# A change to a kernel

A Trainium2 kernel in Tile for eight cores. Each change is traced through the code before it is run; then its result is given, and at the end why.

## The inputs

From the reference program:

~~~python
D_MODEL = 1024
BATCH = 1
SEQ = 2048
DEPTH = 1
HEAD_DIM = 64
N_ATTN_HEADS = 8
N_KV_HEADS = 2
N_GMLP_GROUPS = 8
GMLP_GROUP_DIM = 64
ATTN_WIDTH = N_ATTN_HEADS * HEAD_DIM
KV_WIDTH = N_KV_HEADS * HEAD_DIM
GMLP_WIDTH = N_GMLP_GROUPS * GMLP_GROUP_DIM
MIX_WIDTH = ATTN_WIDTH + GMLP_WIDTH
IN_WIDTH = ATTN_WIDTH + 2 * KV_WIDTH + 2 * GMLP_WIDTH
WINDOW = 128
BLOCK = 128
CHUNK = 128
N_BUCKETS = 32
MAX_DISTANCE = 128
D_FF = -(-8 * D_MODEL // (3 * 256)) * 256
ALPHA = (2 * DEPTH) ** 0.25
BETA = (8 * DEPTH) ** -0.25
LN_EPS = 1e-5
NEG_INF = -1e30
kernel_name = "hymba_gmlp_swa_sink_deepnorm_adaln"
_first_inputs = setup_float32
_narrow_inputs = setup_float32
~~~

The reference program's inputs, by name, type and shape, before any split over the cores:

~~~text
x: bfloat16 [1, 2048, 1024]
c: bfloat16 [1, 1024]
rel_bias: bfloat16 [32, 8]
w_ada: bfloat16 [1, 1024, 6144]
b_ada: bfloat16 [1, 6144]
w_in: bfloat16 [1, 1024, 1792]
b_in: bfloat16 [1, 1792]
attn_sinks: bfloat16 [1, 8]
gmlp_ln_g: bfloat16 [1, 512]
gmlp_ln_b: bfloat16 [1, 512]
gmlp_w_s: bfloat16 [1, 8, 128, 128]
gmlp_b_s: bfloat16 [1, 8, 128]
attn_out_g: bfloat16 [1, 512]
gmlp_out_g: bfloat16 [1, 512]
w_out: bfloat16 [1, 1024, 1024]
ln1_g: bfloat16 [1, 1024]
ln1_b: bfloat16 [1, 1024]
w_gate_up: bfloat16 [1, 1024, 5632]
w_down: bfloat16 [1, 2816, 1024]
ln2_g: bfloat16 [1, 1024]
ln2_b: bfloat16 [1, 1024]
~~~

## The kernel

This version passes the check below.

~~~python
import math
import numpy as np
import ml_dtypes
import concourse.bass as bass
import concourse.tile as tile
from concourse import mybir
BF = mybir.dt.bfloat16
F32 = mybir.dt.float32
ALU = mybir.AluOpType
ACT = mybir.ActivationFunctionType
AX = mybir.AxisListType
D = 1024
KC = 8
FF = 2816
NF = 22
ALPHA = 2.0 ** 0.25
EPS = 1e-5
NEG = -1e30
GROUPS = [list(range(8))]
CORES = ("core_a", "core_b", "hbm")
def input_shard_spec():
    return {"c": (None, CORES), "w_ada": (None, CORES, None)}
def _bucket(n):
    n = np.maximum(np.asarray(n), 0)
    nf = np.maximum(n, 16).astype(np.float32)
    large = 16 + (np.log(nf / np.float32(16)) / math.log(8.0) * 16).astype(np.int32)
    large = np.minimum(large, 31)
    return np.where(n < 16, n, large)
def _consts():
    bf = ml_dtypes.bfloat16
    sq = np.zeros((128, 256), np.float32)
    sq[:, 0:128] = np.eye(128)
    sq[:, 128:256] = np.triu(np.ones((128, 128)))
    small = np.zeros((36, 384 + 512 + 4 + 512), np.float32)
    for k in range(384):
        d = k - 127
        small[_bucket(d) if 0 <= d < 128 else 32, k] = 1.0
    for g in range(8):
        small[g, 384 + g * 64 : 384 + (g + 1) * 64] = 1.0
    for r in range(36):
        small[r, 896 + r % 4] = 1.0
        small[r, 900 + (r % 4) * 128 : 900 + (r % 4 + 1) * 128] = 1.0
    halo = np.zeros((8, 1), np.float32)
    halo[0, 0] = NEG
    return sq.astype(bf), small.astype(bf), halo
def kernel(tc, ins, outs):
    nc = tc.nc
    out = outs[0]
    sq_np, small_np, halo_np = _consts()
    sq_d = nc.inline_tensor(sq_np, name="csq")
    small_d = nc.inline_tensor(small_np, name="csmall")
    halo_d = nc.inline_tensor(halo_np, name="chalo")
    def row(name, lo=0, n=None):
        a = ins[name][0:1, :]
        return a if n is None else a[:, lo : lo + n]
    def dap(name, off, ap):
        return bass.AP(ins[name], off, ap)
    SYNC = mybir.DependencyInfo(mybir.DependencyClass.Sync, mybir.DependencyReason.DATA)
    def after(inst, gate):
        tc.add_manual_dep(inst.ins, gate.ins.name, SYNC, reason="load order")
        return inst
    bulk = []
    def load(dst, src, gate=None, depth=3):
        d = nc.sync.dma_start(out=dst, in_=src)
        if gate is not None:
            after(d, gate)
        elif len(bulk) >= depth:
            after(d, bulk[-depth])
        bulk.append(d)
        return d
    with (
        tc.tile_pool(name="pers", bufs=1) as pp,
        tc.tile_pool(name="wg", bufs=8) as pwg,
        tc.tile_pool(name="wo", bufs=1) as pwo,
        tc.tile_pool(name="zz", bufs=2) as pz,
        tc.tile_pool(name="sm", bufs=2) as psm,
        tc.tile_pool(name="ps", bufs=8, space=bass.MemoryType.PSUM) as pps,
        tc.tile_pool(name="dr", bufs=1, space=bass.MemoryType.DRAM) as pdr,
        tc.manual_schedule(),
    ):
        def bank(dt=F32, n=None, name="bank"):
            return pps.tile([128, n or (512 if dt == F32 else 1024)], dt, name=name, tag="bank")
        early = tc.tile_pool(name="early", bufs=1)
        pe_ = early.__enter__()
        cT = pp.tile([128, 1], BF, name="cT")
        nc.sync.dma_start(out=cT[:], in_=dap("c", 0, [[1, 128], [1, 1]]))
        wadaA = pwg.tile([128, 2048], BF, name="wadaA", tag="wgu")
        nc.sync.dma_start(out=wadaA[:], in_=ins["w_ada"][0, :, 0:2048])
        sq = pp.tile([128, 256], BF, name="sq")
        nc.scalar.dma_start(out=sq[:], in_=sq_d[:, :])
        ident = sq[:, 0:128]
        triu = sq[:, 128:256]
        small = pp.tile([36, 1412], BF, name="small")
        nc.scalar.dma_start(out=small[:], in_=small_d[:, :])
        sc = pp.tile([128, 1], BF, name="sc")
        nc.scalar.activation(sc[:], cT[:], ACT.Silu)
        pid = nc.sync.partition_id()
        own = pid * 256
        prev = ((pid + 7) % 8) * 256 + 128
        x = pp.tile([128, 2, 1024], BF, name="x")
        xh = pe_.tile([128, 1024], BF, name="xh")
        nc.sync.dma_start(out=x[:], in_=ins["x"][0, bass.ds(own, 256), :].rearrange("(b p) d -> p b d", p=128))
        nc.sync.dma_start(out=xh[:], in_=ins["x"][0, bass.ds(prev, 128), :])
        recvA = pp.tile([36, 512], BF, name="recvA")
        recvB = pp.tile([36, 2, 512], BF, name="recvB")
        nc.sync.dma_start(out=recvA[32:36, :], in_=dap("b_ada", 0, [[512, 4], [1, 512]]))
        ws = pwg.tile([128, 8, 128], BF, name="ws", tag="wgu")
        rel = pp.tile([33, 8], BF, name="rel")
        ones = pp.tile([1, 128], BF, name="ones")
        mhalf = pp.tile([128, 8], F32, name="mhalf")
        scr = pp.tile([128, 32], BF, name="scr")
        nc.vector.memset(rel[32:33, :], NEG)
        nc.vector.memset(ones[:], 1.0)
        nc.vector.memset(mhalf[:], -0.5)
        nc.sync.dma_start(out=rel[0:32, :], in_=ins["rel_bias"][:, :])
        brow = pp.tile([1, 1152], BF, name="brow")
        nc.sync.dma_start(out=brow[:], in_=row("b_in", 640, 1152))
        nc.vector.tensor_copy(scr[:], sc[:].to_broadcast([128, 32]))
        def ada_mm(src):
            p = bank(name="ada")
            for j in range(4):
                nc.tensor.matmul(p[32 * j : 32 * j + 32, :], scr[:], src[:, 512 * j : 512 * j + 512],
                                 start=True, stop=True, tile_position=(0, 32 * j))
            return p
        modA = pe_.tile([128, 512], BF, name="modA")
        p = ada_mm(wadaA)
        gateA = nc.vector.tensor_copy(modA[:], p[:])
        with tc.collective(replica_groups=GROUPS, shared_outs=[recvA[0:32, :]], sems=1) as cc:
            (s0,) = cc.sems
            inc = cc.remote_dma_broadcast_einops(recvA[0:32, :], modA[0:128:32, :], remote_sem=s0,
                                                 repeat="R j f -> S (R j) f")
            cc.wait_inc(s0, inc, acquire=[recvA[0:32, :]])
        winv = ins["w_in"][0].rearrange("(k p) n -> p k n", p=128)
        win = pe_.tile([128, KC, 1792], BF, name="win")
        wqr = pwg.tile([128, KC, 512], BF, name="wqr", tag="wgu")
        wadaB = pwg.tile([128, 2, 2048], BF, name="wadaB", tag="wgu")
        wo = pwo.tile([128, KC, 1024], BF, name="wo", tag="wo")
        H0, H1 = slice(0, 4), slice(4, 8)
        load(win[:, H0, 1280:1792], winv[:, H0, 1280:1792], gate=gateA)
        load(win[:, H1, 1280:1792], winv[:, H1, 1280:1792])
        nc.sync.dma_start(out=ws[:], in_=ins["gmlp_w_s"][0].rearrange("g t s -> t g s"))
        load(win[:, H0, 768:1280], winv[:, H0, 768:1280])
        load(win[:, H1, 768:1280], winv[:, H1, 768:1280])
        hT = pe_.tile([128, KC, 384], BF, name="hT")
        for b in (1, 2, 0):
            p = bank(BF, name="xTp")
            src = xh if b == 0 else x[:, b - 1, :]
            for k in range(KC):
                nc.tensor.transpose(p[:, k * 128 : (k + 1) * 128], src[:, k * 128 : (k + 1) * 128], ident)
            dst = hT[:, :, b * 128 : (b + 1) * 128]
            pv3 = p[:].rearrange("p (k t) -> p k t", k=KC)
            if b == 2:
                nc.scalar.activation(dst, pv3, ACT.Copy)
            else:
                nc.vector.tensor_copy(dst, pv3)
        pb = bank(name="pbias")
        nc.tensor.matmul(pb[0:8, 0:384], rel[:], small[0:33, 0:384], start=True, stop=True)
        eb = pp.tile([8, 384], BF, name="eb")
        nc.scalar.activation(eb[:], pb[0:8, 0:384], ACT.Copy)
        edr = pdr.tile([8, 384], BF, name="edr")
        nc.sync.dma_start(out=edr[:], in_=eb[:])
        load(win[:, :, 512:768], winv[:, :, 512:768])
        hmask = pp.tile([128, 1], F32, name="hmask")
        nc.sync.dma_start(out=hmask[:], in_=halo_d[bass.ds(pid, 1), :].to_broadcast([128, 1]))
        sink = pp.tile([128, 8], BF, name="sink")
        nc.sync.dma_start(out=sink[:], in_=dap("attn_sinks", 0, [[0, 128], [1, 8]]))
        bq = pp.tile([128, 5], BF, name="bq")
        nc.sync.dma_start(out=bq[0:64, 0:4], in_=dap("b_in", 0, [[1, 64], [64, 4]]))
        nc.sync.dma_start(out=bq[64:128, 0:4], in_=dap("b_in", 256, [[1, 64], [64, 4]]))
        nc.sync.dma_start(out=bq[:, 4:5], in_=dap("b_in", 512, [[1, 128], [1, 1]]))
        bias = pe_.tile([128, 8, 256], BF, name="bias")
        edr_ap = edr[:]
        nc.sync.dma_start(out=bias[:], in_=bass.AP(edr_ap.tensor, edr_ap.offset, [[1, 128], [384, 8], [1, 256]]))
        lng = pp.tile([128, 2, 512], BF, name="lng")
        nc.sync.dma_start(out=lng[:, 0, :], in_=dap("gmlp_ln_g", 0, [[0, 128], [1, 512]]))
        nc.sync.dma_start(out=lng[:, 1, :], in_=dap("gmlp_ln_b", 0, [[0, 128], [1, 512]]))
        bs = pp.tile([8, 128], BF, name="bs")
        nc.sync.dma_start(out=bs[:], in_=ins["gmlp_b_s"][0])
        wadaBv = ins["w_ada"][0, :, 2048:6144].rearrange("p (s n) -> p s n", s=2)
        load(wadaB[:, 0, :], wadaBv[:, 0, :])
        load(wadaB[:, 1, :], wadaBv[:, 1, :])
        nc.sync.dma_start(out=recvB[32:36, :, :], in_=dap("b_ada", 2048, [[512, 4], [2048, 2], [1, 512]]))
        load(wqr[:, H0, :], winv[:, H0, 0:512])
        load(wqr[:, H1, :], winv[:, H1, 0:512])
        og = pp.tile([128, 8], BF, name="og")
        nc.sync.dma_start(out=og[:, 0:4], in_=dap("attn_out_g", 0, [[1, 128], [128, 4]]))
        nc.sync.dma_start(out=og[:, 4:8], in_=dap("gmlp_out_g", 0, [[1, 128], [128, 4]]))
        wov = ins["w_out"][0].rearrange("(k p) n -> p k n", p=128)
        for k in (4, 6, 0, 2):
            load(wo[:, k : k + 2, :], wov[:, k : k + 2, :])
        l1c = pp.tile([128, 2, 8], BF, name="l1c")
        nc.sync.dma_start(out=l1c[:, 0, :], in_=dap("ln1_g", 0, [[1, 128], [128, 8]]))
        nc.sync.dma_start(out=l1c[:, 1, :], in_=dap("ln1_b", 0, [[1, 128], [128, 8]]))
        wguv = ins["w_gate_up"][0].rearrange("(k p) n -> p k n", p=128)
        wgu = []
        def load_wgu(pool, g, **kw):
            t = pool.tile([128, KC, 512], BF, name=f"wgu{g}", **kw)
            load(t[:, :, 0:256], wguv[:, :, g * 256 : (g + 1) * 256])
            load(t[:, :, 256:512], wguv[:, :, FF + g * 256 : FF + (g + 1) * 256])
            wgu.append(t)
        lnb = {}
        def load_rows(*names):
            for nm in names:
                lnb[nm] = pp.tile([128, 1024], BF, name="bc_" + nm)
                nc.sync.dma_start(out=lnb[nm][:], in_=dap(nm, 0, [[0, 128], [1, 1024]]))
        for g in range(8):
            load_wgu(pwg, g, tag="wgu")
            if g == 3:
                load_rows("ln1_g", "ln1_b")
        load_rows("ln2_g", "ln2_b")
        pm = bank(name="pmA")
        pmv = pm[:, 0:16].rearrange("p (i j) -> p i j", i=4)
        for i in range(4):
            nc.tensor.matmul(pmv[:, i, :], recvA[:, i * 128 : (i + 1) * 128], small[0:36, 896:900], start=True, stop=True)
        mA = pp.tile([128, 16], F32, name="mA")
        pmr = pm[:, 0:16].rearrange("p (i j) -> p j i", i=4)
        mAv = mA[:].rearrange("p (j i) -> p j i", j=4)
        nc.vector.tensor_copy(mAv[:, 0:2, :], pmr[:, 0:2, :])
        nc.vector.tensor_scalar(mAv[:, 2:4, :], pmr[:, 2:4, :], 1.0, None, ALU.add)
        for k in range(KC):
            if k % 3 == 2:
                nc.scalar.activation(hT[:, k, :], hT[:, k, :], ACT.Identity, scale=mA[:, 8 + k : 9 + k], bias=mA[:, k : k + 1])
            else:
                nc.vector.tensor_scalar(hT[:, k, :], hT[:, k, :], mA[:, 8 + k : 9 + k], mA[:, k : k + 1], ALU.mult, ALU.add)
        def rsqrt(dst, src, scale, eps=EPS):
            n = src.shape[-1]
            t = psm.tile([128, 8], F32, name="rs", tag="rs")
            nc.vector.tensor_scalar(t[:, 0:n], src, scale, eps, ALU.mult, ALU.add)
            nc.gpsimd.tensor_tensor(dst, t[:, 0:n], mhalf[:, 0:n], ALU.pow)
        def proj_g(b, what):
            p = bank(name="pg")
            lo = 768 + what * 512
            for k in range(KC):
                nc.tensor.matmul(p[:], hT[:, k, 128 + b * 128 : 256 + b * 128], win[:, k, lo : lo + 512],
                                 start=(k == 0), stop=False)
            nc.tensor.matmul(p[:], ones[:], brow[:, 128 + what * 512 : 640 + what * 512], start=False, stop=True)
            t = pe_.tile([128, 512], BF, name=f"gel{b}{what}")
            nc.scalar.activation(t[:], p[:], ACT.Gelu_apprx_tanh)
            return t
        def g3(t):
            return t[:].rearrange("p (g c) -> p g c", g=8)
        def bc64(t):
            return t[:].unsqueeze(2).to_broadcast([128, 8, 64])
        def gmlp_norm(b, gv):
            gsum = psm.tile([128, 8], F32, name="gsum", tag="gsum")
            nc.vector.tensor_reduce(gsum[:], g3(gv), AX.X, ALU.add)
            mean = psm.tile([128, 8], F32, name="mean", tag="mean")
            nc.vector.tensor_scalar(mean[:], gsum[:], 1.0 / 64, None, ALU.mult)
            vn = pe_.tile([128, 512], BF, name=f"vn{b}")
            nc.vector.tensor_tensor(g3(vn), g3(gv), bc64(mean), ALU.subtract)
            sqv = pe_.tile([128, 512], BF, name=f"sqv{b}", tag="sqv")
            nc.vector.tensor_tensor(sqv[:], vn[:], vn[:], ALU.mult)
            gvar = psm.tile([128, 8], F32, name="gvar", tag="gvar")
            nc.vector.tensor_reduce(gvar[:], g3(sqv), AX.X, ALU.add)
            grs = psm.tile([128, 8], F32, name="grs", tag="grs")
            rsqrt(grs[:], gvar[:], 1.0 / 64)
            return vn, grs
        def gmlp_affine(vn, grs):
            nc.vector.tensor_tensor(g3(vn), g3(vn), bc64(grs), ALU.mult)
            nc.vector.tensor_tensor(vn[:], vn[:], lng[:, 0, :], ALU.mult)
            nc.vector.tensor_tensor(vn[:], vn[:], lng[:, 1, :], ALU.add)
        vb = [proj_g(0, 1), proj_g(1, 1)]
        wsT = pe_.tile([128, 8, 128], BF, name="wsT")
        p = bank(BF, name="wsp")
        for g in range(8):
            nc.tensor.transpose(p[:, g * 128 : (g + 1) * 128], ws[:, g, :], ident)
        nc.vector.tensor_tensor(wsT[:], p[:].rearrange("p (g t) -> p g t", g=8),
                                triu.unsqueeze(1).to_broadcast([128, 8, 128]), ALU.mult)
        ub = [proj_g(0, 0), proj_g(1, 0)]
        vg = [gmlp_norm(b, vb[b]) for b in range(2)]
        modB = pe_.tile([128, 2, 512], BF, name="modB")
        pB = [ada_mm(wadaB[:, s, :]) for s in range(2)]
        for s in range(2):
            nc.scalar.activation(modB[:, s, :], pB[s][:], ACT.Copy)
        with tc.collective(replica_groups=GROUPS, shared_outs=[recvB[0:32]], sems=1) as cc:
            (s0,) = cc.sems
            inc = cc.remote_dma_broadcast_einops(recvB[0:32], modB[0:128:32], remote_sem=s0,
                                                 repeat="R j s f -> S (R j) s f")
            cc.wait_inc(s0, inc, acquire=[recvB[0:32]])
        nsink = pp.tile([128, 8], F32, name="nsink")
        bqf = pp.tile([128, 5], F32, name="bqf")
        ogf = pp.tile([128, 8], F32, name="ogf")
        nc.vector.tensor_copy(bqf[:], bq[:])
        nc.vector.tensor_scalar(nsink[:].rearrange("p (i g u) -> p g i u", g=2, i=2),
                                sink[:].rearrange("p (g i u) -> p g i u", g=2, i=2), -1.0, None, ALU.mult)
        kT = pe_.tile([128, 384], BF, name="kT")
        p = bank(name="pk")
        for k in range(KC):
            nc.tensor.matmul(p[:, 0:384], win[:, k, 512:640], hT[:, k, :], start=(k == 0), stop=(k == KC - 1))
        nc.scalar.activation(kT[:], p[:, 0:384], ACT.Identity, bias=bqf[:, 4:5])
        v = pe_.tile([128, 3, 128], BF, name="v")
        p = bank(name="pv")
        for b in range(3):
            pv_ = p[:, b * 128 : (b + 1) * 128]
            for k in range(KC):
                nc.tensor.matmul(pv_, hT[:, k, b * 128 : (b + 1) * 128], win[:, k, 640:768], start=(k == 0), stop=False)
            nc.tensor.matmul(pv_, ones[:], brow[:, 0:128], start=False, stop=True)
        nc.scalar.activation(v[:], p[:, 0:384].rearrange("p (b c) -> p b c", b=3), ACT.Identity)
        gmlp_affine(*vg[0])
        for kh in range(2):
            for g in range(2):
                ks = slice(kh * 4, kh * 4 + 4)
                nc.vector.tensor_copy(
                    win[:, ks, 0:512].rearrange("p k (i g d) -> p k i g d", i=4, g=2)[:, :, :, g, :],
                    wqr[:, ks, g * 256 : (g + 1) * 256].rearrange("p k (i d) -> p k i d", i=4))
        qT = pe_.tile([128, 4, 256], BF, name="qT")
        def proj_q(i):
            p = bank(name="pq")
            for k in range(KC):
                nc.tensor.matmul(p[:, 0:256], win[:, k, i * 128 : (i + 1) * 128], hT[:, k, 128:384], start=(k == 0), stop=(k == KC - 1))
            nc.vector.tensor_scalar(qT[:, i, :], p[:, 0:256], bqf[:, i : i + 1], 0.125, ALU.add, ALU.mult)
        gbc = pp.tile([128, 2, 1024], BF, name="gbc")
        def gate_rows(w, s, j0):
            for h in range(2):
                p = bank(name="pgb")
                nc.tensor.matmul(p[:], small[0:36, 900 + (j0 + h) * 128 : 1028 + (j0 + h) * 128], recvB[:, s, :],
                                 start=True, stop=True)
                nc.scalar.activation(gbc[:, w, h * 512 : (h + 1) * 512], p[:], ACT.Copy, scale=1.0 / ALPHA)
        def fold(eng, k):
            eng.tensor_tensor(wo[:, k, :], wo[:, k, :], gbc[:, 0, :], ALU.mult)
        def columns2():
            pm = bank(name="pmB")
            pmv = pm[:, 0:32].rearrange("p (s i j) -> p s i j", s=2, i=4)
            for s in range(2):
                for i in range(4):
                    nc.tensor.matmul(pmv[:, s, i, :], recvB[:, s, i * 128 : (i + 1) * 128], small[0:36, 896:900], start=True, stop=True)
            mB = pp.tile([128, 16], F32, name="mB")
            pmr = pm[:, 0:32].rearrange("p (s i j) -> p s j i", s=2, i=4)
            nc.vector.tensor_copy(mB[:, 0:8].rearrange("p (j i) -> p j i", j=2), pmr[:, 0, 2:4, :])
            nc.vector.tensor_scalar(mB[:, 8:16].rearrange("p (j i) -> p j i", j=2), pmr[:, 1, 0:2, :], 1.0, None, ALU.add)
            ab = pp.tile([128, 2, 8], F32, name="ab")
            nc.vector.tensor_tensor(ab[:, 0, :], l1c[:, 0, :], mB[:, 8:16], ALU.mult)
            nc.vector.tensor_tensor(ab[:, 1, :], l1c[:, 1, :], mB[:, 8:16], ALU.mult)
            nc.vector.tensor_tensor(ab[:, 1, :], ab[:, 1, :], mB[:, 0:8], ALU.add)
            return ab
        att = [dict(), dict()]
        def qk(b, i2):
            a = att[b]
            pts = a[i2] = [bank(name="lgA"), bank(name="lgB")]
            for u in range(2):
                i = i2 * 2 + u
                for half in range(2):
                    lo = 64 * half
                    nc.tensor.matmul(pts[half][:, u * 256 : (u + 1) * 256], qT[lo : lo + 64, i, b * 128 : (b + 1) * 128],
                                     kT[lo : lo + 64, b * 128 : b * 128 + 256], start=True, stop=True,
                                     tile_position=(lo, 0))
        def softmax_group(b, i2):
            a = att[b]
            pts = a[i2]
            if i2 == 0:
                for nm in ("rmax", "negm", "den"):
                    a[nm] = psm.tile([128, 8], F32, name=nm, tag=nm)
                a["P"] = pe_.tile([128, 8, 256], BF, name=f"P{b}")
            rmax, negm, den, P = a["rmax"], a["negm"], a["den"], a["P"]
            bt = bias0 if b == 0 else bias
            for half in range(2):
                for u in range(2):
                    h, n = i2 * 2 + u + 4 * half, i2 * 4 + half * 2 + u
                    sl = pts[half][:, u * 256 : (u + 1) * 256]
                    nc.vector.tensor_tensor_reduce(sl, sl, bt[:, h, ::-1], 1.0, NEG, ALU.add, ALU.max, rmax[:, n : n + 1])
            ns = slice(i2 * 4, i2 * 4 + 4)
            nc.vector.scalar_tensor_tensor(negm[:, ns], rmax[:, ns], -1.0, nsink[:, ns], ALU.mult, ALU.min)
            for half in range(2):
                for u in range(2):
                    h, n = i2 * 2 + u + 4 * half, i2 * 4 + half * 2 + u
                    nc.scalar.activation(P[:, h, :], pts[half][:, u * 256 : (u + 1) * 256], ACT.Exp,
                                         bias=negm[:, n : n + 1], accum_out=den[:, n : n + 1])
        def softmax_end(b):
            a = att[b]
            es = psm.tile([128, 8], F32, name="es", tag="es")
            nc.vector.tensor_tensor(es[:], a["negm"][:], nsink[:], ALU.subtract)
            nc.scalar.activation(es[:], es[:], ACT.Exp)
            nc.vector.tensor_tensor(a["den"][:], a["den"][:], es[:], ALU.add)
            a["rinv"] = psm.tile([128, 8], F32, name="rinv", tag="rinv")
            rv = a["rinv"][:].rearrange("p (g i u) -> p g i u", g=2, i=2)
            dv = a["den"][:].rearrange("p (i g u) -> p g i u", g=2, i=2)
            nc.vector.reciprocal(rv, dv)
        ORDER = [0, 1, 4, 5, 2, 3, 6, 7]
        def p_transpose(b, q4):
            a = att[b]
            if q4 == 0:
                a["PT"] = pe_.tile([128, 8, 2, 128], BF, name=f"PT{b}", tag="PT")
            p = bank(BF, name="ptp")
            for n, h in enumerate(ORDER[q4 * 4 : q4 * 4 + 4]):
                for half in range(2):
                    o = (n * 2 + half) * 128
                    nc.tensor.transpose(p[:, o : o + 128], a["P"][:, h, half * 128 : (half + 1) * 128], ident)
            dst = a["PT"][:, q4 * 4 : q4 * 4 + 4].rearrange("p a b c -> p (a b c)")
            if q4 == 0:
                nc.vector.tensor_copy(dst, p[:])
            else:
                nc.scalar.activation(dst, p[:], ACT.Copy)
        def pv(b):
            a = att[b]
            po = bank(name="po")
            for n, h in enumerate(ORDER):
                for half in range(2):
                    nc.tensor.matmul(po[:, h * 64 : (h + 1) * 64], a["PT"][:, n, half, :],
                                     v[:, b + half, (h // 4) * 64 : (h // 4) * 64 + 64], start=(half == 0), stop=(half == 1))
            at = pe_.tile([128, 512], BF, name=f"at{b}", tag="at")
            nc.vector.tensor_tensor(g3(at), po[:].rearrange("p (h d) -> p h d", h=8), bc64(a["rinv"]), ALU.mult)
            return at
        mT = [pe_.tile([128, KC, 128], BF, name=f"mT{b}") for b in range(2)]
        junk = pe_.tile([128, 512], BF, name="junk")
        def rms_of(w, t):
            ssq = psm.tile([128, 1], F32, name="ssq", tag=f"ssq{w}")
            nc.scalar.activation(junk[:], t[:], ACT.Square, accum_out=ssq[:])
            rms = psm.tile([128, 1], F32, name="rms", tag=f"rms{w}")
            rsqrt(rms[:], ssq[:], 1.0 / 512)
            return rms
        def mix_T(b, w, t, rms):
            nc.vector.tensor_scalar(t[:], t[:], rms[:], None, ALU.mult)
            p = bank(BF, name="mtp")
            for k in range(4):
                nc.tensor.transpose(p[:, k * 128 : (k + 1) * 128], t[:, k * 128 : (k + 1) * 128], ident)
            for k in range(4):
                kk = w * 4 + k
                if k % 2:
                    nc.scalar.activation(mT[b][:, kk, :], p[:, k * 128 : (k + 1) * 128], ACT.Copy, scale=ogf[:, kk : kk + 1])
                else:
                    nc.vector.tensor_scalar(mT[b][:, kk, :], p[:, k * 128 : (k + 1) * 128], ogf[:, kk : kk + 1], None, ALU.mult)
        def gmlp_mix(b):
            vn = vg[b][0]
            pg = bank(name="pmix")
            nc.tensor.matmul(pg[:], bs[:], small[0:8, 384:896], start=True, stop=True, skip_group_check=True)
            for g in range(8):
                nc.tensor.matmul(pg[:, g * 64 : (g + 1) * 64], wsT[:, g, :], vn[:, g * 64 : (g + 1) * 64],
                                 start=False, stop=True, skip_group_check=True)
            return pg
        def gate(b, pg):
            gm = pe_.tile([128, 512], BF, name=f"gm{b}", tag="gm")
            nc.vector.tensor_tensor(gm[:], pg[:], ub[b][:], ALU.mult)
            return gm
        h2T = pp.tile([128, KC, 256], BF, name="h2T")
        x1 = x
        def normalize(pz2, dst):
            st = psm.tile([128, 2, 6], F32, name="st", tag="st")
            for h in range(2):
                nc.vector.bn_stats(st[:, h, :], pz2[h][:])
            mv = psm.tile([128, 2], F32, name="mv", tag="mv")
            nc.vector.bn_aggr(mv[:], st[:].rearrange("p a b -> p (a b)"))
            rstd = psm.tile([128, 1], F32, name="rstd", tag="rstd")
            rsqrt(rstd[:], mv[:, 1:2], 1.0, EPS / ALPHA ** 2)
            nmr = psm.tile([128, 1], F32, name="nmr", tag="nmr")
            nc.vector.scalar_tensor_tensor(nmr[:], mv[:, 0:1], -1.0, rstd[:], ALU.mult, ALU.mult)
            nc.scalar.activation(dst[:, 0:512], pz2[0][:], ACT.Identity, scale=rstd[:], bias=nmr[:])
            nc.vector.tensor_scalar(dst[:, 512:1024], pz2[1][:], mv[:, 0:1], rstd[:], ALU.subtract, ALU.mult)
        def outproj(b, ks, pz2, start, stop):
            for h in range(2):
                hs = slice(h * 512, (h + 1) * 512)
                if start:
                    nc.tensor.matmul(pz2[h][:], ident, x[:, b, hs], start=True, stop=False)
                for k in ks:
                    nc.tensor.matmul(pz2[h][:], mT[b][:, k, :], wo[:, k, hs], start=False, stop=stop and k == ks[-1])
        def ln1(b, pz2):
            n1 = pz.tile([128, 1024], BF, name="n1", tag="n1")
            normalize(pz2, n1)
            return n1
        def ln1_T(b, n1):
            p = bank(BF, name="h2p")
            for k in range(KC):
                nc.tensor.transpose(p[:, k * 128 : (k + 1) * 128], n1[:, k * 128 : (k + 1) * 128], ident)
            for k in range(KC):
                dst = h2T[:, k, b * 128 : (b + 1) * 128]
                srcp = p[:, k * 128 : (k + 1) * 128]
                if k % 2:
                    nc.scalar.activation(dst, srcp, ACT.Identity, bias=ab[:, 1, k : k + 1], scale=ab[:, 0, k : k + 1])
                else:
                    nc.vector.tensor_scalar(dst, srcp, ab[:, 0, k : k + 1], ab[:, 1, k : k + 1], ALU.mult, ALU.add)
            nc.gpsimd.tensor_tensor(x1[:, b, :], n1[:], lnb["ln1_g"][:], ALU.mult)
            nc.gpsimd.tensor_tensor(x1[:, b, :], x1[:, b, :], lnb["ln1_b"][:], ALU.add)
        GM, AT = (4, 5, 6, 7), (0, 1, 2, 3)
        proj_q(0)
        bias0 = pe_.tile([128, 8, 256], BF, name="bias0")
        nc.vector.tensor_scalar(bias0[:, :, 128:256], bias[:, :, 128:256], hmask[:], None, ALU.add)
        nc.vector.tensor_copy(bias0[:, :, 0:128], bias[:, :, 0:128])
        proj_q(1)
        gate_rows(0, 0, 0)
        gmlp_affine(*vg[1])
        proj_q(2)
        nc.vector.tensor_copy(ogf[:], og[:])
        fold(nc.gpsimd, 6)
        proj_q(3)
        fold(nc.vector, 4)
        qk(0, 0)
        qk(0, 1)
        pg0 = gmlp_mix(0)
        pg1 = gmlp_mix(1)
        softmax_group(0, 0)
        gm0 = gate(0, pg0)
        rms0 = rms_of(1, gm0)
        fold(nc.gpsimd, 7)
        softmax_group(0, 1)
        mix_T(0, 1, gm0, rms0)
        gm1 = gate(1, pg1)
        rms1 = rms_of(1, gm1)
        fold(nc.gpsimd, 2)
        fold(nc.vector, 5)
        qk(1, 0)
        softmax_end(0)
        softmax_group(1, 0)
        mix_T(1, 1, gm1, rms1)
        z0 = [bank(name=f"z0{h}") for h in range(2)]
        outproj(0, GM, z0, True, False)
        p_transpose(0, 0)
        p_transpose(0, 1)
        qk(1, 1)
        fold(nc.vector, 0)
        at0 = pv(0)
        rmsa0 = rms_of(0, at0)
        fold(nc.gpsimd, 3)
        softmax_group(1, 1)
        z1 = [bank(name=f"z1{h}") for h in range(2)]
        outproj(1, GM, z1, True, False)
        fold(nc.vector, 1)
        mix_T(0, 0, at0, rmsa0)
        softmax_end(1)
        p_transpose(1, 0)
        p_transpose(1, 1)
        outproj(0, AT, z0, False, True)
        at1 = pv(1)
        rmsa1 = rms_of(0, at1)
        gate_rows(1, 1, 2)
        ab = columns2()
        n10 = ln1(0, z0)
        mix_T(1, 0, at1, rmsa1)
        outproj(1, AT, z1, False, True)
        ln1_T(0, n10)
        n11 = ln1(1, z1)
        early.__exit__(None, None, None)
        with tc.tile_pool(name="late", bufs=1, reuse_waits="tile") as pl:
            for g in range(8, 11):
                load_wgu(pl, g)
            wd = pl.tile([128, NF, 1024], BF, name="wd")
            wdv = ins["w_down"][0].rearrange("(f p) n -> p f n", p=128)
            for f in range(0, NF, 2):
                load(wd[:, f : f + 2, :], wdv[:, f : f + 2, :])
            actT = pl.tile([128, NF, 256], BF, name="actT")
            def ffn(f, lo, hi):
                n = hi - lo
                t = wgu[f // 2]
                o = (f % 2) * 128
                p = bank(name="pgu")
                for w in range(2):
                    for k in range(KC):
                        nc.tensor.matmul(p[:, w * n : (w + 1) * n], t[:, k, w * 256 + o : w * 256 + o + 128],
                                         h2T[:, k, lo:hi], start=(k == 0), stop=(k == KC - 1))
                sg = psm.tile([128, 256], BF, name="sg", tag="sg")
                nc.scalar.activation(sg[:, 0:n], p[:, 0:n], ACT.Silu)
                nc.vector.tensor_tensor(actT[:, f, lo:hi], sg[:, 0:n], p[:, n : 2 * n], ALU.mult)
            NB0 = 5
            for f in range(NB0):
                ffn(f, 0, 128)
                if f == 2:
                    ln1_T(1, n11)
            for f in range(NB0):
                ffn(f, 128, 256)
            for f in range(NB0, NF):
                ffn(f, 0, 256)
                if f >= 13:
                    for c in range((f - 13) * 22 // 9, (f - 12) * 22 // 9):
                        nc.vector.tensor_tensor(wd[:, c, :], wd[:, c, :], gbc[:, 1, :], ALU.mult)
            for b in range(2):
                pz2 = [bank(name=f"pd{h}") for h in range(2)]
                for h in range(2):
                    hs = slice(h * 512, (h + 1) * 512)
                    nc.tensor.matmul(pz2[h][:], ident, x1[:, b, hs], start=True, stop=False)
                    for f in range(NF):
                        nc.tensor.matmul(pz2[h][:], actT[:, f, b * 128 : (b + 1) * 128], wd[:, f, hs],
                                         start=False, stop=(f == NF - 1))
                ob = pz.tile([128, 1024], BF, name="ob", tag="n1")
                normalize(pz2, ob)
                nc.vector.tensor_tensor(ob[:], ob[:], lnb["ln2_g"][:], ALU.mult)
                nc.vector.tensor_tensor(ob[:], ob[:], lnb["ln2_b"][:], ALU.add)
                every = pwo.tile([128, 8, 1024], BF, name=f"every{b}", tag="wo")
                with tc.collective(replica_groups=GROUPS, shared_outs=[every[:]], sems=1) as cc:
                    (s0,) = cc.sems
                    inc = cc.remote_dma_broadcast_einops(every[:], ob[:], remote_sem=s0, repeat="R p f -> S p R f")
                    cc.wait_inc(s0, inc, acquire=[every[:]])
                nc.sync.dma_start(out=out[0].rearrange("(r b p) d -> b p r d", r=8, b=2)[b], in_=every[:])
~~~

## The check

Each version is built for the chip and then run in the instruction-level simulator with its race detector on. The run must end, and the outputs must be finite and agree with the reference within bounds. A version can fail by a data race, a semaphore race, a deadlock, NaN or inf, wrong values, a read of memory that it has not written, or a refusal by the build. The simulator fills memory that was never written with NaN and refuses most reads of bytes that still belong to an earlier tile. Tile gives a tile its slot at its first write; tiles of one tag take their slots in the order in which the code first writes them, while other ready work may be reordered; a deadlock over slots is found when the kernel is built.

## Change 1, to the kernel above

~~~diff
--- before.py
+++ after.py
@@ -134,13 +134,12 @@
         win = pe_.tile([128, KC, 1792], BF, name="win")
         wqr = pwg.tile([128, KC, 512], BF, name="wqr", tag="wgu")
         wadaB = pwg.tile([128, 2, 2048], BF, name="wadaB", tag="wgu")
+        wadaBv = ins["w_ada"][0, :, 2048:6144].rearrange("p (s n) -> p s n", s=2)
         wo = pwo.tile([128, KC, 1024], BF, name="wo", tag="wo")
         H0, H1 = slice(0, 4), slice(4, 8)
         load(win[:, H0, 1280:1792], winv[:, H0, 1280:1792], gate=gateA)
         load(win[:, H1, 1280:1792], winv[:, H1, 1280:1792])
-        nc.sync.dma_start(out=ws[:], in_=ins["gmlp_w_s"][0].rearrange("g t s -> t g s"))
-        load(win[:, H0, 768:1280], winv[:, H0, 768:1280])
-        load(win[:, H1, 768:1280], winv[:, H1, 768:1280])
+        load(win[:, :, 512:768], winv[:, :, 512:768])
         hT = pe_.tile([128, KC, 384], BF, name="hT")
         for b in (1, 2, 0):
             p = bank(BF, name="xTp")
@@ -159,32 +158,33 @@
         nc.scalar.activation(eb[:], pb[0:8, 0:384], ACT.Copy)
         edr = pdr.tile([8, 384], BF, name="edr")
         nc.sync.dma_start(out=edr[:], in_=eb[:])
-        load(win[:, :, 512:768], winv[:, :, 512:768])
+        load(win[:, H0, 768:1280], winv[:, H0, 768:1280])
+        load(win[:, H1, 768:1280], winv[:, H1, 768:1280])
+        bq = pp.tile([128, 5], BF, name="bq")
+        nc.sync.dma_start(out=bq[:, 4:5], in_=dap("b_in", 512, [[1, 128], [1, 1]]))
+        load(wadaB[:, 0, :], wadaBv[:, 0, :])
+        load(wadaB[:, 1, :], wadaBv[:, 1, :])
+        lng = pp.tile([128, 2, 512], BF, name="lng")
+        nc.sync.dma_start(out=lng[:, 0, :], in_=dap("gmlp_ln_g", 0, [[0, 128], [1, 512]]))
+        nc.sync.dma_start(out=lng[:, 1, :], in_=dap("gmlp_ln_b", 0, [[0, 128], [1, 512]]))
+        load(wqr[:, H0, :], winv[:, H0, 0:512])
+        load(wqr[:, H1, :], winv[:, H1, 0:512])
+        nc.sync.dma_start(out=ws[:], in_=ins["gmlp_w_s"][0].rearrange("g t s -> t g s"))
+        bs = pp.tile([8, 128], BF, name="bs")
+        nc.sync.dma_start(out=bs[:], in_=ins["gmlp_b_s"][0])
+        nc.sync.dma_start(out=recvB[32:36, :, :], in_=dap("b_ada", 2048, [[512, 4], [2048, 2], [1, 512]]))
+        nc.sync.dma_start(out=bq[0:64, 0:4], in_=dap("b_in", 0, [[1, 64], [64, 4]]))
+        nc.sync.dma_start(out=bq[64:128, 0:4], in_=dap("b_in", 256, [[1, 64], [64, 4]]))
+        og = pp.tile([128, 8], BF, name="og")
+        nc.sync.dma_start(out=og[:, 0:4], in_=dap("attn_out_g", 0, [[1, 128], [128, 4]]))
+        nc.sync.dma_start(out=og[:, 4:8], in_=dap("gmlp_out_g", 0, [[1, 128], [128, 4]]))
         hmask = pp.tile([128, 1], F32, name="hmask")
         nc.sync.dma_start(out=hmask[:], in_=halo_d[bass.ds(pid, 1), :].to_broadcast([128, 1]))
         sink = pp.tile([128, 8], BF, name="sink")
         nc.sync.dma_start(out=sink[:], in_=dap("attn_sinks", 0, [[0, 128], [1, 8]]))
-        bq = pp.tile([128, 5], BF, name="bq")
-        nc.sync.dma_start(out=bq[0:64, 0:4], in_=dap("b_in", 0, [[1, 64], [64, 4]]))
-        nc.sync.dma_start(out=bq[64:128, 0:4], in_=dap("b_in", 256, [[1, 64], [64, 4]]))
-        nc.sync.dma_start(out=bq[:, 4:5], in_=dap("b_in", 512, [[1, 128], [1, 1]]))
         bias = pe_.tile([128, 8, 256], BF, name="bias")
         edr_ap = edr[:]
         nc.sync.dma_start(out=bias[:], in_=bass.AP(edr_ap.tensor, edr_ap.offset, [[1, 128], [384, 8], [1, 256]]))
-        lng = pp.tile([128, 2, 512], BF, name="lng")
-        nc.sync.dma_start(out=lng[:, 0, :], in_=dap("gmlp_ln_g", 0, [[0, 128], [1, 512]]))
-        nc.sync.dma_start(out=lng[:, 1, :], in_=dap("gmlp_ln_b", 0, [[0, 128], [1, 512]]))
-        bs = pp.tile([8, 128], BF, name="bs")
-        nc.sync.dma_start(out=bs[:], in_=ins["gmlp_b_s"][0])
-        wadaBv = ins["w_ada"][0, :, 2048:6144].rearrange("p (s n) -> p s n", s=2)
-        load(wadaB[:, 0, :], wadaBv[:, 0, :])
-        load(wadaB[:, 1, :], wadaBv[:, 1, :])
-        nc.sync.dma_start(out=recvB[32:36, :, :], in_=dap("b_ada", 2048, [[512, 4], [2048, 2], [1, 512]]))
-        load(wqr[:, H0, :], winv[:, H0, 0:512])
-        load(wqr[:, H1, :], winv[:, H1, 0:512])
-        og = pp.tile([128, 8], BF, name="og")
-        nc.sync.dma_start(out=og[:, 0:4], in_=dap("attn_out_g", 0, [[1, 128], [128, 4]]))
-        nc.sync.dma_start(out=og[:, 4:8], in_=dap("gmlp_out_g", 0, [[1, 128], [128, 4]]))
         wov = ins["w_out"][0].rearrange("(k p) n -> p k n", p=128)
         for k in (4, 6, 0, 2):
             load(wo[:, k : k + 2, :], wov[:, k : k + 2, :])
@@ -260,12 +260,21 @@
             nc.vector.tensor_tensor(vn[:], vn[:], lng[:, 0, :], ALU.mult)
             nc.vector.tensor_tensor(vn[:], vn[:], lng[:, 1, :], ALU.add)
         vb = [proj_g(0, 1), proj_g(1, 1)]
-        wsT = pe_.tile([128, 8, 128], BF, name="wsT")
-        p = bank(BF, name="wsp")
-        for g in range(8):
-            nc.tensor.transpose(p[:, g * 128 : (g + 1) * 128], ws[:, g, :], ident)
-        nc.vector.tensor_tensor(wsT[:], p[:].rearrange("p (g t) -> p g t", g=8),
-                                triu.unsqueeze(1).to_broadcast([128, 8, 128]), ALU.mult)
+        bkf = pp.tile([128, 1], F32, name="bkf")
+        nc.vector.tensor_copy(bkf[:], bq[:, 4:5])
+        kT = pe_.tile([128, 384], BF, name="kT")
+        p = bank(name="pk")
+        for k in range(KC):
+            nc.tensor.matmul(p[:, 0:384], win[:, k, 512:640], hT[:, k, :], start=(k == 0), stop=(k == KC - 1))
+        nc.scalar.activation(kT[:], p[:, 0:384], ACT.Identity, bias=bkf[:])
+        v = pe_.tile([128, 3, 128], BF, name="v")
+        p = bank(name="pv")
+        for b in range(3):
+            pv_ = p[:, b * 128 : (b + 1) * 128]
+            for k in range(KC):
+                nc.tensor.matmul(pv_, hT[:, k, b * 128 : (b + 1) * 128], win[:, k, 640:768], start=(k == 0), stop=False)
+            nc.tensor.matmul(pv_, ones[:], brow[:, 0:128], start=False, stop=True)
+        nc.scalar.activation(v[:], p[:, 0:384].rearrange("p (b c) -> p b c", b=3), ACT.Identity)
         ub = [proj_g(0, 0), proj_g(1, 0)]
         vg = [gmlp_norm(b, vb[b]) for b in range(2)]
         modB = pe_.tile([128, 2, 512], BF, name="modB")
@@ -277,38 +286,30 @@
             inc = cc.remote_dma_broadcast_einops(recvB[0:32], modB[0:128:32], remote_sem=s0,
                                                  repeat="R j s f -> S (R j) s f")
             cc.wait_inc(s0, inc, acquire=[recvB[0:32]])
-        nsink = pp.tile([128, 8], F32, name="nsink")
-        bqf = pp.tile([128, 5], F32, name="bqf")
-        ogf = pp.tile([128, 8], F32, name="ogf")
-        nc.vector.tensor_copy(bqf[:], bq[:])
-        nc.vector.tensor_scalar(nsink[:].rearrange("p (i g u) -> p g i u", g=2, i=2),
-                                sink[:].rearrange("p (g i u) -> p g i u", g=2, i=2), -1.0, None, ALU.mult)
-        kT = pe_.tile([128, 384], BF, name="kT")
-        p = bank(name="pk")
-        for k in range(KC):
-            nc.tensor.matmul(p[:, 0:384], win[:, k, 512:640], hT[:, k, :], start=(k == 0), stop=(k == KC - 1))
-        nc.scalar.activation(kT[:], p[:, 0:384], ACT.Identity, bias=bqf[:, 4:5])
-        v = pe_.tile([128, 3, 128], BF, name="v")
-        p = bank(name="pv")
-        for b in range(3):
-            pv_ = p[:, b * 128 : (b + 1) * 128]
-            for k in range(KC):
-                nc.tensor.matmul(pv_, hT[:, k, b * 128 : (b + 1) * 128], win[:, k, 640:768], start=(k == 0), stop=False)
-            nc.tensor.matmul(pv_, ones[:], brow[:, 0:128], start=False, stop=True)
-        nc.scalar.activation(v[:], p[:, 0:384].rearrange("p (b c) -> p b c", b=3), ACT.Identity)
         gmlp_affine(*vg[0])
+        gmlp_affine(*vg[1])
+        wsT = pe_.tile([128, 8, 128], BF, name="wsT")
+        p = bank(BF, name="wsp")
+        for g in range(8):
+            nc.tensor.transpose(p[:, g * 128 : (g + 1) * 128], ws[:, g, :], ident)
+        nc.vector.tensor_tensor(wsT[:], p[:].rearrange("p (g t) -> p g t", g=8),
+                                triu.unsqueeze(1).to_broadcast([128, 8, 128]), ALU.mult)
         for kh in range(2):
             for g in range(2):
                 ks = slice(kh * 4, kh * 4 + 4)
                 nc.vector.tensor_copy(
                     win[:, ks, 0:512].rearrange("p k (i g d) -> p k i g d", i=4, g=2)[:, :, :, g, :],
                     wqr[:, ks, g * 256 : (g + 1) * 256].rearrange("p k (i d) -> p k i d", i=4))
+        nsink = pp.tile([128, 8], F32, name="nsink")
+        bqf = pp.tile([128, 4], F32, name="bqf")
+        ogf = pp.tile([128, 8], F32, name="ogf")
+        nc.vector.tensor_scalar(bqf[:], bq[:, 0:4], 0.125, None, ALU.mult)
         qT = pe_.tile([128, 4, 256], BF, name="qT")
         def proj_q(i):
             p = bank(name="pq")
             for k in range(KC):
                 nc.tensor.matmul(p[:, 0:256], win[:, k, i * 128 : (i + 1) * 128], hT[:, k, 128:384], start=(k == 0), stop=(k == KC - 1))
-            nc.vector.tensor_scalar(qT[:, i, :], p[:, 0:256], bqf[:, i : i + 1], 0.125, ALU.add, ALU.mult)
+            nc.scalar.activation(qT[:, i, :], p[:, 0:256], ACT.Identity, bias=bqf[:, i : i + 1], scale=0.125)
         gbc = pp.tile([128, 2, 1024], BF, name="gbc")
         def gate_rows(w, s, j0):
             for h in range(2):
@@ -344,27 +345,30 @@
                     nc.tensor.matmul(pts[half][:, u * 256 : (u + 1) * 256], qT[lo : lo + 64, i, b * 128 : (b + 1) * 128],
                                      kT[lo : lo + 64, b * 128 : b * 128 + 256], start=True, stop=True,
                                      tile_position=(lo, 0))
-        def softmax_group(b, i2):
+        def row_max(b, i2):
             a = att[b]
             pts = a[i2]
             if i2 == 0:
                 for nm in ("rmax", "negm", "den"):
                     a[nm] = psm.tile([128, 8], F32, name=nm, tag=nm)
                 a["P"] = pe_.tile([128, 8, 256], BF, name=f"P{b}")
-            rmax, negm, den, P = a["rmax"], a["negm"], a["den"], a["P"]
+            rmax, negm = a["rmax"], a["negm"]
             bt = bias0 if b == 0 else bias
-            for half in range(2):
-                for u in range(2):
+            for u in range(2):
+                for half in range(2):
                     h, n = i2 * 2 + u + 4 * half, i2 * 4 + half * 2 + u
                     sl = pts[half][:, u * 256 : (u + 1) * 256]
                     nc.vector.tensor_tensor_reduce(sl, sl, bt[:, h, ::-1], 1.0, NEG, ALU.add, ALU.max, rmax[:, n : n + 1])
             ns = slice(i2 * 4, i2 * 4 + 4)
             nc.vector.scalar_tensor_tensor(negm[:, ns], rmax[:, ns], -1.0, nsink[:, ns], ALU.mult, ALU.min)
+        def exps(b, i2):
+            a = att[b]
+            pts = a[i2]
             for half in range(2):
                 for u in range(2):
                     h, n = i2 * 2 + u + 4 * half, i2 * 4 + half * 2 + u
-                    nc.scalar.activation(P[:, h, :], pts[half][:, u * 256 : (u + 1) * 256], ACT.Exp,
-                                         bias=negm[:, n : n + 1], accum_out=den[:, n : n + 1])
+                    nc.scalar.activation(a["P"][:, h, :], pts[half][:, u * 256 : (u + 1) * 256], ACT.Exp,
+                                         bias=a["negm"][:, n : n + 1], accum_out=a["den"][:, n : n + 1])
         def softmax_end(b):
             a = att[b]
             es = psm.tile([128, 8], F32, name="es", tag="es")
@@ -376,7 +380,7 @@
             dv = a["den"][:].rearrange("p (i g u) -> p g i u", g=2, i=2)
             nc.vector.reciprocal(rv, dv)
         ORDER = [0, 1, 4, 5, 2, 3, 6, 7]
-        def p_transpose(b, q4):
+        def p_transpose(b, q4, eng):
             a = att[b]
             if q4 == 0:
                 a["PT"] = pe_.tile([128, 8, 2, 128], BF, name=f"PT{b}", tag="PT")
@@ -386,7 +390,7 @@
                     o = (n * 2 + half) * 128
                     nc.tensor.transpose(p[:, o : o + 128], a["P"][:, h, half * 128 : (half + 1) * 128], ident)
             dst = a["PT"][:, q4 * 4 : q4 * 4 + 4].rearrange("p a b c -> p (a b c)")
-            if q4 == 0:
+            if eng is nc.vector:
                 nc.vector.tensor_copy(dst, p[:])
             else:
                 nc.scalar.activation(dst, p[:], ACT.Copy)
@@ -397,14 +401,16 @@
                 for half in range(2):
                     nc.tensor.matmul(po[:, h * 64 : (h + 1) * 64], a["PT"][:, n, half, :],
                                      v[:, b + half, (h // 4) * 64 : (h // 4) * 64 + 64], start=(half == 0), stop=(half == 1))
-            at = pe_.tile([128, 512], BF, name=f"at{b}", tag="at")
+            at = pe_.tile([128, 512], BF, name=f"at{b}")
             nc.vector.tensor_tensor(g3(at), po[:].rearrange("p (h d) -> p h d", h=8), bc64(a["rinv"]), ALU.mult)
             return at
         mT = [pe_.tile([128, KC, 128], BF, name=f"mT{b}") for b in range(2)]
         junk = pe_.tile([128, 512], BF, name="junk")
-        def rms_of(w, t):
+        def square(w, t):
             ssq = psm.tile([128, 1], F32, name="ssq", tag=f"ssq{w}")
             nc.scalar.activation(junk[:], t[:], ACT.Square, accum_out=ssq[:])
+            return ssq
+        def rms_of(w, ssq):
             rms = psm.tile([128, 1], F32, name="rms", tag=f"rms{w}")
             rsqrt(rms[:], ssq[:], 1.0 / 512)
             return rms
@@ -428,7 +434,7 @@
                                  start=False, stop=True, skip_group_check=True)
             return pg
         def gate(b, pg):
-            gm = pe_.tile([128, 512], BF, name=f"gm{b}", tag="gm")
+            gm = pe_.tile([128, 512], BF, name=f"gm{b}")
             nc.vector.tensor_tensor(gm[:], pg[:], ub[b][:], ALU.mult)
             return gm
         h2T = pp.tile([128, KC, 256], BF, name="h2T")
@@ -470,60 +476,65 @@
             nc.gpsimd.tensor_tensor(x1[:, b, :], n1[:], lnb["ln1_g"][:], ALU.mult)
             nc.gpsimd.tensor_tensor(x1[:, b, :], x1[:, b, :], lnb["ln1_b"][:], ALU.add)
         GM, AT = (4, 5, 6, 7), (0, 1, 2, 3)
+        bias0 = pe_.tile([128, 8, 256], BF, name="bias0")
+        nc.gpsimd.tensor_scalar(bias0[:, :, 128:256], bias[:, :, 128:256], hmask[:], None, ALU.add)
+        nc.gpsimd.tensor_copy(bias0[:, :, 0:128], bias[:, :, 0:128])
         proj_q(0)
-        bias0 = pe_.tile([128, 8, 256], BF, name="bias0")
-        nc.vector.tensor_scalar(bias0[:, :, 128:256], bias[:, :, 128:256], hmask[:], None, ALU.add)
-        nc.vector.tensor_copy(bias0[:, :, 0:128], bias[:, :, 0:128])
+        gm = [gate(b, gmlp_mix(b)) for b in range(2)]
+        sqs = [square(1, gm[0]), square(1, gm[1])]
         proj_q(1)
         gate_rows(0, 0, 0)
-        gmlp_affine(*vg[1])
+        nc.vector.tensor_copy(ogf[:], og[:])
+        nc.vector.tensor_scalar(nsink[:].rearrange("p (i g u) -> p g i u", g=2, i=2),
+                                sink[:].rearrange("p (g i u) -> p g i u", g=2, i=2), -1.0, None, ALU.mult)
+        rms0 = rms_of(1, sqs[0])
+        rms1 = rms_of(1, sqs[1])
         proj_q(2)
-        nc.vector.tensor_copy(ogf[:], og[:])
-        fold(nc.gpsimd, 6)
+        fold(nc.gpsimd, 4)
+        fold(nc.gpsimd, 5)
+        mix_T(0, 1, gm[0], rms0)
         proj_q(3)
-        fold(nc.vector, 4)
+        fold(nc.vector, 6)
         qk(0, 0)
         qk(0, 1)
-        pg0 = gmlp_mix(0)
-        pg1 = gmlp_mix(1)
-        softmax_group(0, 0)
-        gm0 = gate(0, pg0)
-        rms0 = rms_of(1, gm0)
-        fold(nc.gpsimd, 7)
-        softmax_group(0, 1)
-        mix_T(0, 1, gm0, rms0)
-        gm1 = gate(1, pg1)
-        rms1 = rms_of(1, gm1)
-        fold(nc.gpsimd, 2)
-        fold(nc.vector, 5)
+        mix_T(1, 1, gm[1], rms1)
+        fold(nc.vector, 7)
+        row_max(0, 0)
+        exps(0, 0)
+        row_max(0, 1)
+        exps(0, 1)
         qk(1, 0)
-        softmax_end(0)
-        softmax_group(1, 0)
-        mix_T(1, 1, gm1, rms1)
         z0 = [bank(name=f"z0{h}") for h in range(2)]
         outproj(0, GM, z0, True, False)
-        p_transpose(0, 0)
-        p_transpose(0, 1)
+        row_max(1, 0)
+        softmax_end(0)
         qk(1, 1)
-        fold(nc.vector, 0)
-        at0 = pv(0)
-        rmsa0 = rms_of(0, at0)
-        fold(nc.gpsimd, 3)
-        softmax_group(1, 1)
+        exps(1, 0)
+        fold(nc.gpsimd, 0)
+        fold(nc.gpsimd, 1)
         z1 = [bank(name=f"z1{h}") for h in range(2)]
         outproj(1, GM, z1, True, False)
-        fold(nc.vector, 1)
+        p_transpose(0, 0, nc.vector)
+        p_transpose(0, 1, nc.scalar)
+        row_max(1, 1)
+        exps(1, 1)
+        at0 = pv(0)
+        sqa0 = square(0, at0)
+        rmsa0 = rms_of(0, sqa0)
+        fold(nc.vector, 2)
+        fold(nc.vector, 3)
+        softmax_end(1)
+        p_transpose(1, 0, nc.vector)
+        p_transpose(1, 1, nc.scalar)
         mix_T(0, 0, at0, rmsa0)
-        softmax_end(1)
-        p_transpose(1, 0)
-        p_transpose(1, 1)
+        at1 = pv(1)
+        sqa1 = square(0, at1)
+        rmsa1 = rms_of(0, sqa1)
         outproj(0, AT, z0, False, True)
-        at1 = pv(1)
-        rmsa1 = rms_of(0, at1)
         gate_rows(1, 1, 2)
         ab = columns2()
+        mix_T(1, 0, at1, rmsa1)
         n10 = ln1(0, z0)
-        mix_T(1, 0, at1, rmsa1)
         outproj(1, AT, z1, False, True)
         ln1_T(0, n10)
         n11 = ln1(1, z1)
~~~

### Trace

1. The diff in order, without judgement.
 - Loads: `wadaBv` is defined earlier. The K/V columns `win[:, :, 512:768]` load before 768:1280. `ws`, `wadaB`, `wqr`, `bq`, `lng`, `bs`, `og`, `recvB[32:36]`, `hmask`, `sink`, `bias` change places on the sync queue. Tag "wgu" (8 slots) gets a new first-write order.
 - `kT` and `v` move before `ub`, with a new `bkf` [128,1]. `wsT` and `gmlp_affine(*vg[1])` move after collective B.
 - `bqf` becomes [128,4], scaled by 0.125. `proj_q` evacuates on ScalarE.
 - `softmax_group` splits into `row_max` and `exps`. `p_transpose` takes an engine. `rms_of` splits into `square` and `rms_of`.
 - `at{b}` and `gm{b}` lose shared tags. `bias0` moves to GpSimd.
 - The main sequence is reordered: folds, mixes, qk, z0/z1.

2. "wgu" slots. First writes now run `wadaA`, `wadaB`, `wqr`, `ws`, then `wgu0` to `wgu7`: 12 tiles, 8 slots. `wgu0`–`wgu3` fill slots 5–8; `wgu4` needs one release, `wadaA` by `ada_mm(wadaA)`. `wgu5`–`wgu7` need `wadaB`, `wqr`, `ws`. Does any of those releases need a sync DMA queued behind `wgu5`? `wadaB` is read by `ada_mm` after `ub`, which needs `win`, `brow`, `hT`, all loaded earlier. `ws` is read by the eight transposes; their bank needs only earlier evacuations. `wqr` is read by the four VectorE copies, behind `gmlp_affine`, which needs `lng` and `grs`. All those loads precede `load_wgu`. Only `load_rows("ln2_g", "ln2_b")` and the late loads follow. No cycle here.

3. The depth chain. `bulk` holds `win` H0 1280, H1 1280, then 512:768. The fourth load, H0 768:1280, waits for `bulk[-3]`, the gated first. Each edge points backward to an earlier load on the same sync queue, so it cannot close a circle. The `edr` write stays after `eb` and before `bias`; the `bias` read uses the same handle and stays later in the code.

4. Bytes before reads. `bkf` reads `bq[:, 4:5]`, written by the `b_in` 512 DMA above it. `bqf` reads `bq[:, 0:4]`, both halves loaded. `nsink` is now written after `gate_rows(0, 0, 0)`; its first reader is `row_max(0, 0)`, later. `ogf` is copied before `mix_T(0, 1, ...)`. `hmask` and `bias` load before the GpSimd `bias0` operations. `recvB[32:36]` loads before `gate_rows`, and the collective writes only partitions 0–31. `wsT` and both `vn` are finished before `gmlp_mix`. Every name has a writer.

5. Arithmetic of `proj_q`. Old: (p + b)·0.125. New: `scale=0.125`, bias 0.125·b. The Trainium skill's ScalarE page gives func(scale·in + bias), so the values agree. `bqf[:, i : i + 1]` stays within 4 columns for i = 0..3, and k uses `bkf`.

6. Is `bias0` legal on GpSimd? Operands `bias`, `bias0` and `hmask` are all SBUF; the PSUM prohibition does not apply. NEG reaches only columns 128:256 as before; the other half is copied. `row_max` reads `bias0` afterwards through the tile dependency. GpSimd reaches `bias0` after the `gmlp_norm` pows, and `bias` comes from a sync DMA ahead of the slot-limited `wgu` loads. That wait ends.

7. Space. Persistent tiles, padded to 32 B, come to about 33,216 bytes; "wgu" 65,536; "wo" 16,384; "n1" 4,096; `psm` 2,240; `early` 82,432 including the extra 2,048 for `at`/`gm`. The sum is 203,904 against about 208 KiB usable, so about 8,900 remain. The late pool needs 80,896, less than `early`. It fits.

8. Bank slots. Walk live tiles at each allocation.
 - `proj_q(0)`, two `pmix`, `pgb` and `mtp` are each evacuated close by.
 - `qk(0,0)` and `qk(0,1)` hold 4; `mtp` for `mix_T(1,1)` makes 5; `exps(0,0)` and `exps(0,1)` free four.
 - `qk(1,0)` 2, `z0` 4, `qk(1,1)` 6, all before `exps(1,0)`, which frees 2 → 4. `z1` → 6.
 - `ptp` for (0,0) 7, then (0,1) at most 8, both copied at once. `exps(1,1)` frees two; `po` makes 5.
 - Later `pgb`, `pmB`, `mtp` join `z0`, `z1` and stay below 8.
 Would strict rotation matter? `z0` outlives eight further allocations in the old order as well (2 z0, 2 ptp, 2 qk, po, 2 z1), so that version, which builds, shows that slots come from free ones. No deadlock.

9. Small tags, two slots each. `ssq1`: `sqs[0]`, `sqs[1]`; `rms1`: `rms0`, `rms1`; `ssq0`/`rms0` tags: two each. `rmax`, `negm`, `den`: b = 0 and b = 1, never a third. "rs" is reused after its GpSimd `pow`; the gmlp pows for `rms0`/`rms1` stand before `fold(nc.gpsimd, 4)`, and the folds need only `wo` and `gbc`. "PT" has one slot: `p_transpose(1, 0, ...)` follows `pv(0)`, the last reader of `PT0`. No later release is needed by an earlier instruction.

10. Is each `wo` chunk folded exactly once before use? GpSimd 4, 5, 0, 1; VectorE 6, 7, 2, 3. `outproj(0, GM, ...)` follows 4–7; `outproj(0, AT, ...)` follows 0–3. `gbc[:, 0]` is written by `gate_rows(0, 0, 0)` before the first fold. `gbc[:, 1]` is a separate half.

11. Softmax split. `exps(0, 0)` follows `row_max(0, 0)`, which writes `negm[:, 0:4]`; `exps(0, 1)` uses 4:8. `softmax_end(0)` comes after both, `softmax_end(1)` after `exps(1, 0)` and `exps(1, 1)`. Swapping the `u` and `half` loops keeps the same (h, n) pairs: u=1, half=0, i2=0 gives h=1, n=1; u=0, half=1 gives h=4, n=2. `pv` multiplies by `rinv`, written in `softmax_end` beforehand for each b.

12. PSUM collisions and accumulation. VectorE `row_max` and ScalarE `exps` share a bank, as do the `mtp` readers; Tile orders same-bank pairs. `z0` opens with `start=True` in its own banks, and AT continues without it after other matmuls. The Trainium skill's PSUM page says that clearing covers only the written bank, so interleaved groups in other banks do not disturb it. `pmix` keeps its single start before eight partial writes.

13. Scoping. `gm = [gate(b, gmlp_mix(b)) ...]` uses names already defined; `gate`'s local `gm` is separate. Distinct names without tags already coexist in `pe_` (`gel{b}{what}`, four live). `eng is nc.vector` picks only the copy engine; either branch writes the same bytes. `ab` exists before `ln1_T`.

14. Residual order: `mix_T(1, 0, at1, rmsa1)` precedes `outproj(1, AT, z1, ...)`; `ln1_T(0)` overwrites `x[:, 0]` after `outproj(0)` consumed it. Collective B sends `modB` with unchanged code and semaphores.

15. Weighing: no fault stands. The riskiest new access is `ws` taking its slot late and being released after collective B while `wgu` loads wait on sync; step 2 closes it, as all loads before `ada_mm(wadaB)`, the transposes and the `wqr` copies precede `load_wgu`. What is left is the builder's acceptance of the GpSimd `tensor_scalar` with a per-partition scalar. The forecast is a pass.

Verdict before the run: it passes the check (chance of passing: 88 in 100).

### Result

The version passed the check.

## Why change 1 passed

A near version deadlocked:

~~~text
concourse.bass_interp.DeadlockException: Deadlock detected!
Tile gm1_489 (needed by I-490, InstTensorTensor from kernel.py::438) is waiting for a slot of tag 'gm' of pool 'early' (bufs=1); all of that tag's slots are held by gm0_477.
If the tiles on a line above must be live at the same time, raise bufs= for their tag or give some of them another tag.
Core 0, ins I-494, InstActivation from kernel.py::411 deadlocked waiting for instruction I-490, InstTensorTensor from kernel.py::438 to complete in instruction I-494
Core 0, ins I-504, InstActivation from kernel.py::312 deadlocked waiting for instruction I-494, InstActivation from kernel.py::411 to start in instruction I-504
[cut]
~~~

From that version to this one:

~~~diff
--- before.py
+++ after.py
@@ -402,5 +402,5 @@
                     nc.tensor.matmul(po[:, h * 64 : (h + 1) * 64], a["PT"][:, n, half, :],
                                      v[:, b + half, (h // 4) * 64 : (h // 4) * 64 + 64], start=(half == 0), stop=(half == 1))
-            at = pe_.tile([128, 512], BF, name=f"at{b}", tag="at")
+            at = pe_.tile([128, 512], BF, name=f"at{b}")
             nc.vector.tensor_tensor(g3(at), po[:].rearrange("p (h d) -> p h d", h=8), bc64(a["rinv"]), ALU.mult)
             return at
@@ -435,5 +435,5 @@
             return pg
         def gate(b, pg):
-            gm = pe_.tile([128, 512], BF, name=f"gm{b}", tag="gm")
+            gm = pe_.tile([128, 512], BF, name=f"gm{b}")
             nc.vector.tensor_tensor(gm[:], pg[:], ub[b][:], ALU.mult)
             return gm
~~~

The easiest place to break was `gm = [gate(b, gmlp_mix(b)) for b in range(2)]`: both gates now run before `mix_T(0, 1, gm[0], rms0)`. In the kernel before the change, `mix_T(0, 1, gm0, rms0)` stood before `gm1 = gate(1, pg1)`, so one shared slot was enough.

The line that keeps it right is `gm = pe_.tile([128, 512], BF, name=f"gm{b}")`. Without a tag, `gm0` and `gm1` have separate slots in `early`. The near version kept `tag="gm"` with `bufs=1`. Its message says `gm1_489`, needed by I-490, waits while `gm0_477` holds every slot. `gm0` cannot be released before `mix_T(0, 1, ...)`, whose VectorE scaling and TensorE transposes stand after both gates. I-494 waits for I-490, and I-504 waits for I-494 to start; from the code these are likely the `Square` of `gm1` and the following `proj_q` evacuation, both on ScalarE. The rule, from the message, is that tiles that must be live at the same time need more `bufs` or other tags.

The `at` hunk looks unnecessary: `mix_T(0, 0, at0, rmsa0)` still precedes `at1 = pv(1)`. That variant was not run.

The trace in hindsight. The forecast was right. Steps 7 and 13 touched the deciding edit, counting its 2,048 bytes and accepting the untagged names, but no step asked whether one `gm` slot would block; step 15 named `ws` as the riskiest access.

Step 1 is half false in "`wsT` and `gmlp_affine(*vg[1])` move after collective B": `wsT` does, but `gmlp_affine(*vg[1])` already stood after it, behind `gate_rows(0, 0, 0)`, and moved up.

Step 2 is false in "Only `load_rows("ln2_g", "ln2_b")` and the late loads follow": the two final `nc.sync.dma_start(out=out[0]...` stores follow too.

Step 8 is false in "eight further allocations in the old order as well (2 z0, 2 ptp, 2 qk, po, 2 z1)". The list adds to nine and counts `z0` itself. After `z0`, ten banks were allocated before `outproj(0, AT, ...)` and fourteen before `ln1(0, z0)`.

The pass settles step 15's doubt about the GpSimd `tensor_scalar` in the check; a chip was not run.

To carry over. When a reorder moves a second tile's first write ahead of the first tile's last reader, check every shared tag against its `bufs`, and where `bufs` does not cover the tiles that must be live at the same time, confirm that the tag was split or enlarged in the same change.
